# A change to a kernel

A Trainium2 kernel in Tile. Each change is traced through the code before it is run; then its result is given, and at the end why.

## The inputs

From the reference program:

~~~python
D_MODEL = 1024
BATCH = 1
SEQ = 256
DEPTH = 2
N_MIXERS = 2
Q_BLOCK = 128
ROPE_THETA = 10000.0
NORM_EPS = 1e-6
DIFF_HEAD_DIM = 64
DIFF_HEADS = D_MODEL // (2 * DIFF_HEAD_DIM)
DIFF_QK_WIDTH = DIFF_HEADS * 2 * DIFF_HEAD_DIM
DIFF_V_DIM = 2 * DIFF_HEAD_DIM
DIFF_V_WIDTH = DIFF_HEADS * DIFF_V_DIM
MLA_NOPE = 128
MLA_ROPE = 64
MLA_QK_DIM = MLA_NOPE + MLA_ROPE
MLA_V = 128
MLA_HEADS = D_MODEL // MLA_V
MLA_Q_LORA = 3 * D_MODEL // 8
MLA_KV_LORA = D_MODEL // 4
MLA_A_WIDTH = MLA_Q_LORA + MLA_KV_LORA + MLA_ROPE
N_GROUPS = 8
EXPERTS_PER_GROUP = 8
N_EXPERTS = N_GROUPS * EXPERTS_PER_GROUP
TOP_K = 2
EXPERT_FF = D_MODEL // 4
kernel_name = "hybrid_diffattn_mla_hiermoe"
_drawn_inputs = setup_inputs
def setup_inputs(seed: int = 0) -> dict:
    key = jax.random.key(seed)
    ks = iter(jax.random.split(key, 40))
    nd = (DEPTH + 1) // 2
    nm = DEPTH // 2
    def nrm(shape, scale):
        return jax.random.normal(next(ks), shape, jnp.float32) * scale
    def gain(shape):
        return 1.0 + nrm(shape, 0.05)
    D = D_MODEL
    return {
        "x": nrm((BATCH, SEQ, D), 1.0),
        "attn_norm": gain((DEPTH, D)),
        "ffn_norm": gain((DEPTH, D)),
        "diff_w_in": nrm((nd, D, 2 * DIFF_QK_WIDTH + DIFF_V_WIDTH), D ** -0.5),
        "diff_q_norm": gain((nd, DIFF_HEAD_DIM)),
        "diff_k_norm": gain((nd, DIFF_HEAD_DIM)),
        "diff_lambda_q1": nrm((nd, DIFF_HEAD_DIM), 0.1),
        "diff_lambda_k1": nrm((nd, DIFF_HEAD_DIM), 0.1),
        "diff_lambda_q2": nrm((nd, DIFF_HEAD_DIM), 0.1),
        "diff_lambda_k2": nrm((nd, DIFF_HEAD_DIM), 0.1),
        "diff_subln": gain((nd, DIFF_V_DIM)),
        "diff_w_out": nrm((nd, DIFF_V_WIDTH, D), DIFF_V_WIDTH ** -0.5),
        "mla_w_a": nrm((nm, D, MLA_A_WIDTH), D ** -0.5),
        "mla_q_a_norm": gain((nm, MLA_Q_LORA)),
        "mla_kv_a_norm": gain((nm, MLA_KV_LORA)),
        "mla_w_qb": nrm((nm, MLA_Q_LORA, MLA_HEADS * MLA_QK_DIM), MLA_Q_LORA ** -0.5),
        "mla_w_kvb": nrm((nm, MLA_KV_LORA, MLA_HEADS * (MLA_NOPE + MLA_V)), MLA_KV_LORA ** -0.5),
        "mla_q_norm": gain((nm, MLA_QK_DIM)),
        "mla_k_norm": gain((nm, MLA_QK_DIM)),
        "mla_w_out": nrm((nm, MLA_HEADS * MLA_V, D), (MLA_HEADS * MLA_V) ** -0.5),
        "moe_w_group": nrm((DEPTH, D, N_GROUPS), D ** -0.5),
        "moe_b_group": nrm((DEPTH, N_GROUPS), 0.01),
        "moe_w_expert": nrm((DEPTH, D, N_EXPERTS), D ** -0.5),
        "moe_b_expert": nrm((DEPTH, N_EXPERTS), 0.01),
        "moe_w_gate": nrm((DEPTH, N_EXPERTS, D, EXPERT_FF), D ** -0.5),
        "moe_w_up": nrm((DEPTH, N_EXPERTS, D, EXPERT_FF), D ** -0.5),
        "moe_w_down": nrm((DEPTH, N_EXPERTS, EXPERT_FF, D), EXPERT_FF ** -0.5),
    }
def setup_inputs(seed=0):
    import zlib
    import numpy as np
    out = dict(_drawn_inputs(seed))
    spreads = {}
    factors = {'diff_lambda_k2': 4.276,
     'mla_q_a_norm': 5.71,
     'mla_kv_a_norm': 3.01,
     'mla_q_norm': 7.664,
     'mla_k_norm': 5.253,
     'moe_b_group': 3.861,
     'moe_b_expert': 4.061}
    for name, (base, spread) in spreads.items():
        noise = np.random.default_rng([zlib.crc32(name.encode()), seed]).standard_normal(out[name].shape)
        drawn = base * np.exp(spread * noise) if base else spread * noise
        out[name] = __import__('jax').numpy.asarray(drawn.astype(out[name].dtype))
    for name, factor in factors.items():
        out[name] = (out[name] * factor).astype(out[name].dtype)
    return out
~~~

## The kernel

This version passes the check below. Parts that the changes do not touch are left out, as marked.

~~~python
import math
from contextlib import ExitStack
from itertools import zip_longest
import concourse.bass as bass
import concourse.tile as tile
from concourse import mybir
from concourse._compat import with_exitstack
F32 = mybir.dt.float32
F32R = mybir.dt.float32r
BF = mybir.dt.bfloat16
I32 = mybir.dt.int32
U32 = mybir.dt.uint32
# ... lines 13 to 31 left out
fl1 FG10 FG11 fc fe0 fe1 fw0 fw1 fv
# ... lines 33 to 48 left out
fe1 fw0 fw1 fv
"""
ROOMS = 10
# ... lines 52 to 62 left out
):
    nc = tc.nc
    PE, ACT, DVE, POOL, SP = nc.tensor, nc.scalar, nc.vector, nc.gpsimd, nc.sync
    consts = ctx.enter_context(tc.tile_pool(name="consts", bufs=1))
    wpool = ctx.enter_context(tc.tile_pool(name="wpool", bufs=1))
    work = ctx.enter_context(tc.tile_pool(name="work", bufs=2))
    psum = ctx.enter_context(tc.tile_pool(name="psum", bufs=2, space=PSUM))
    ctx.enter_context(tc.manual_schedule(engines={mybir.EngineType.SP}))
    def psum_bank():
        return psum.tile([128, 512], F32, name="bank", bufs=8)
    def area(name, cols=2048):
        return work.tile([128, cols], F32, name="area" + name, bufs=1)
    def temp(cols):
        return work.tile([128, 512], F32, name="temp", bufs=3)[:, 0:cols]
    def val(cols):
        return work.tile([128, 512], F32, name="val", bufs=2)[:, 0:cols]
    def prob():
        return work.tile([128, 2, 384], F32, name="prob", bufs=2)
    rooms = [None] * ROOMS
# ... lines 82 to 84 left out
    renew(*range(ROOMS))
    def v(part, k, n, off=0):
        return part[:, off:off + k * n].rearrange("p (k n) -> p k n", k=k)
# ... lines 88 to 99 left out
    def expert_room(layer, e, part):
        return RING[layer][(3 * (e // 2) + (2 if part == "d" else e % 2)) % ROOMS]
    def load_expert(layer, e, parts, cuts=1, only=None):
        for c in range(cuts) if only is None else [only]:
            for part in parts:
                i = expert_room(layer, e, part)
                if part == "d":
                    ns = slice(1024 // cuts * c, 1024 // cuts * (c + 1))
                    SP.dma_start(v(half(i, e % 2), 2, 1024)[:, :, ns], pk(moe_w_down[layer, e], 2)[:, :, ns])
                else:
                    ks = slice(8 // cuts * c, 8 // cuts * (c + 1))
                    w = {"g": moe_w_gate, "u": moe_w_up}[part]
                    SP.dma_start(v(half(i, part == "u"), 8, 256)[:, ks], pk(w[layer, e], 8)[:, ks])
    def load_unit(layer, n):
        pair, j = divmod(n, 3)
        if pair < 31:
            if j < 2:
                load_expert(layer, 2 * pair + j, "gu")
            else:
                for e in (2 * pair, 2 * pair + 1):
                    if e != 6:
                        load_expert(layer, e, "d")
        elif pair == 31:
            for c in range(4 * (j > 0)):
                for e in (62, 63):
                    load_expert(layer, e, "gu" if j == 1 else "d", 4, c)
        elif layer == 0 and n - 96 < len(latent_loads):
# ... lines 127 to 141 left out
    def load_pack(src, layout, eng):
        cols = sum(n for _, n in layout)
        t = temp(cols) if layout is ONCE else consts.tile([128, cols], F32, name=f"pack{len(packs)}")
# ... lines 145 to 155 left out
    def packed(name):
        for t, layout in zip(packs, (EARLY, ONCE, LATE)):
            at = 0
            for n, cols in layout:
                if n == name:
                    return t[:, at:at + cols]
                at += cols
# ... lines 163 to 166 left out
    ACT.preload_act_table_set("natural_log_exp_and_others")
    jp = work.tile([128, 512], I32, name="temp", bufs=3)[:, 0:128]
# ... lines 169 to 184 left out
    start.enter_context(tc.manual_schedule(engines={e.engine for e in (PE, ACT, DVE, POOL, SP)}))
# ... lines 186 to 198 left out
    columns = consts.tile([128, 4], F32, name="columns")
    gg, nlam, gs = (columns[:, j:j + 1] for j in range(3))
# ... lines 201 to 210 left out
        def step(name):
            def add(f):
                steps[name] = f
            return add
# ... lines 215 to 220 left out
    def rsqrt_mean(r, ss, n, sq=None, plus=None, times=None, split=False):
        cols = r.shape[1]
        var = work.tile([128, 8], F32, name="var")[:, 0:cols]
        t = work.tile([128, 8], F32, name="newt")[:, 0:cols]
# ... lines 225 to 229 left out
        def first():
# ... lines 231 to 237 left out
        if split == 2:
            return first, newton
        first()
# ... lines 241 to 243 left out
    def all_manual():
        return tc.manual_schedule(engines={e.engine for e in (PE, ACT, DVE, POOL, SP)})
    def square_x(tb):
        ss = work.tile([128, 1], F32, name="ss", bufs=2)
        ACT.activation(work.tile([128, D], BF, name="temp", bufs=3), xs[:, tb, :], AF.Square, accum_out=ss)
        return ss
    def turn_x(tb, kk, by):
        tp = psum_bank().rearrange("p (k t) -> p k t", k=4)
        for k in range(4):
            PE.transpose(tp[:, k, :], xs[:, tb, 4 * kk + k::8] if by == 8 else xs[:, tb, 512 * kk + 128 * k:512 * kk + 128 * k + 128], ident)
        return tp
    def gained(dst, tp, gain, k0, n):
        DVE.tensor_tensor(dst, tp, gain[:, k0:k0 + n, None].to_broadcast([128, n, dst.shape[2]]), op=OP.mult)
    def norm_steps(step, layer, hi, lo):
# ... lines 258 to 272 left out
        def columns(tb, kk):
            t, sl = {}, (slice(None), slice(4 * kk, 4 * kk + 4), slice(128 * tb, 128 * tb + 128))
            @step(f"I{tb}{kk}")
            def _():
                t["T"] = turn_x(tb, kk, (8, 1)[layer])
            @step(f"ig{tb}{kk}")
            def _():
                t["x"] = temp(512).rearrange("p (k t) -> p k t", k=4)
                gained(t["x"], t["T"], g_norm[:, layer, :], 4 * kk, 4)
            step(f"ih{tb}{kk}")(lambda: ACT.copy(hi[sl], t["x"]))
            for c, eng in (("il", DVE), ("ip", POOL)):
                step(f"{c}{tb}{kk}")(lambda eng=eng: eng.tensor_tensor(lo[sl], t["x"], hi[sl].bitcast(F32), op=OP.subtract))
        for tb in range(2):
            block(tb)
            for kk in range(2):
                columns(tb, kk)
        return rr
    def piece_steps(step):
        def pieces(name, hi, lo, w):
            for c, f in (("h", ACT.copy), ("j", POOL.tensor_copy)):
# ... lines 293 to 296 left out
    def out_steps(steps, step, products):
        done = {}
        def piece(name, n):
            @step(f"{name}{n}")
            def _():
                if name not in done:
                    done[name] = products[name]()
                steps[f"{name.lower()}{n}"] = done[name][n](later=True)
# ... lines 305 to 307 left out
    def split(hi, lo, src, eng):
        ACT.copy(hi, src)
        eng.tensor_tensor(lo, src, hi.bitcast(F32), op=OP.subtract)
    W_LO_LAST, X_LO_LAST = ((1, 0), (0, 0), (0, 1)), ((0, 0), (0, 1), (1, 0))
    HI_FIRST = ((0, 0), (1, 0), (0, 1))
    def mm3(out, a, b, last=True, first=True, order=W_LO_LAST):
        n = 3 * len(a)
        j = 0
        for x_, w_ in order:
            for k in range(len(a)):
                PE.matmul(out, a[k][x_].bitcast(F32R), b[k][w_].bitcast(F32R), start=first and j == 0,
                          stop=last and j == n - 1)
                j += 1
    def out_proj(o, h0, b, order=W_LO_LAST):
        def piece(tb, nh, later=False):
            acc = psum_bank()
            ts, ns = slice(128 * tb, 128 * tb + 128), slice(512 * nh, 512 * nh + 512)
            mm3(acc, [(o[0][:, h0 + h, ts], o[1][:, h0 + h, ts]) for h in range(len(b))],
                [(hi[:, ns], lo[:, ns]) for hi, lo in b], order=order)
# ... lines 327 to 354 left out
    def diff_attention():
# ... lines 356 to 360 left out
        def lambdas():
            DVE.tensor_mul(gg, g_nope[:, 0:1], g_nope[:, 1:2])
            lt = temp(128).rearrange("p (l d) -> p l d", l=2)
# ... lines 364 to 371 left out
        def wv(slot):
            return v(slot[0], 8, 512), v(slot[1], 8, 256)
        steps, step = step_book()
# ... lines 375 to 382 left out
        def pair(i):
            s = {}
            qk = spare[:, 0:1024].rearrange("p (b s d) -> p b s d", b=2, s=8)
            for c, name in enumerate("qkv"):
                cs = slice(0, 256) if c == 2 else slice(256 * c, 256 * c + 256)
                def part(at, ks, c=c, cs=cs):
                    return lambda: wv(at)[c == 2][:, ks, cs]
                for n, ks in (("vw"[j], slice(4 * j, 4 * j + 4)) for j in range(2)) if name + str(i) == "v0" else [(name, slice(0, 8))]:
                    pieces(f"{n}{i}", part(rh, ks), part(rl, ks), part((rooms[i], half(6 + i // 2, i % 2)), ks))
# ... lines 392 to 396 left out
            def product(tb, c, out):
# ... lines 398 to 400 left out
                mm3(out, [(hi[:, k, ts], lo[:, k, ts]) for k in range(8)],
                    [(w[0][:, k, cs], w[1][:, k, cs]) for k in range(8)],
                    order=HI_FIRST if i + tb < 1 and c == 2 else W_LO_LAST if c < 2 else X_LO_LAST)
            for tb in range(2):
# ... lines 405 to 417 left out
                def _(t=t):
                    t["sq"] = temp(512).rearrange("p (s d) -> p s d", s=8)
# ... lines 420 to 427 left out
                def _(tb=tb, t=t):
# ... lines 429 to 431 left out
                    t["rot"] = temp(512).rearrange("p (a s d) -> p a s d", a=2, s=4)
# ... lines 433 to 444 left out
                def _(tb=tb, t=t):
                    t["T"] = psum_bank().rearrange("p (j t) -> p j t", j=4)
                    for j in range(4):
                        PE.transpose(t["T"][:, j, :], qk[:, tb, 2 * j:2 * j + 2, :], ident)
                step(f"t{i}{tb}")(lambda t=t, ts=ts: ACT.copy(T[:, :, ts], t["T"]))
            for h in range(2):
                t = s.setdefault(("h", h), {})
                @step(f"S{i}{h}")
                def _(h=h, t=t):
                    t["s"] = banks = [psum_bank()[:, 0:384] for _ in range(2)]
                    for j in range(2):
                        PE.matmul(diagonal(banks[j]), ident_b, maskb, start=True, stop=False, skip_group_check=True)
                    for tb in range(2):
                        for j in range(2):
                            at = slice(64 * j, 64 * j + 64)
                            PE.matmul(banks[j][:, SPAN[tb]], T[at, h, 128 * tb:128 * tb + 128], T[at, 2 + h, 0:128 * tb + 128],
# ... lines 461 to 477 left out
                def _(t=t):
                    t["A"] = psum_bank().rearrange("p (j t) -> p j t", j=4)
                    for j in range(3):
                        PE.transpose(t["A"][:, j, :], t["e"][0][:, 0, 128 * j:128 * j + 128], ident)
                @step(f"a{i}{h}")
                def _(t=t):
                    t["a"] = work.tile([128, 3, 128], F32, name="aT0")
                    ACT.copy(t["a"], t["A"][:, 0:3, :])
                @step(f"U{i}{h}")
                def _(h=h, t=t):
# ... lines 488 to 491 left out
                    PE.matmul(o[:, 0, h, :], aT[:, 0, :], vv[:, 0, hs], start=True, stop=True)
                    PE.matmul(o[:, 1, h, :], aT[:, 1, :], vv[:, 0, hs], start=True, stop=False)
                    PE.matmul(o[:, 1, h, :], aT[:, 2, :], vv[:, 1, hs], start=False, stop=True)
            @step(f"g{i}")
            def _():
                s["o4"] = s["o"].rearrange("p b h d -> p (b h) d")
                s["sq"] = temp(512).rearrange("p (j d) -> p j d", j=4)
# ... lines 499 to 507 left out
            def _():
                in_turns(s["no"][1])
                s["on"] = temp(512).rearrange("p (j d) -> p j d", j=4)
                for tb in range(2):
                    j = slice(2 * tb, 2 * tb + 2)
                    DVE.tensor_tensor(s["on"][:, j, :], s["o4"][:, j, :], s["ro"][:, j, None].to_broadcast([128, 2, 128]),
                                      op=OP.mult)
            @step(f"O{i}")
            def _():
                s["O"] = psum_bank().rearrange("p (b h t) -> p b h t", b=2, h=2)
                for tb in range(2):
                    for h in range(2):
                        PE.transpose(s["O"][:, tb, h, :], s["on"][:, 2 * tb + h, :], ident)
            def turned(tb):
                hs, ts = slice(2 * (i % 2), 2 * (i % 2) + 2), slice(128 * tb, 128 * tb + 128)
                return [t[:, hs, ts] for t in (oA if i < 2 else both["B"])], s["O"][:, tb]
            @step(f"oh{i}")
            def _():
                if i == 2:
                    both["B"] = halves(area("B"))
                for tb in range(2):
                    (h, _), o = turned(tb)
                    ACT.activation(h, o, AF.Copy, scale=gs)
            @step(f"ol{i}")
            def _():
                for tb in range(2):
                    (h, l), o = turned(tb)
# ... lines 535 to 537 left out
        pair_b = {h: [v(part, 2, 1024, off) for off in (0, 2048)] for h, part in ((0, rh[0]), (2, rl[0]))}
# ... lines 539 to 548 left out
        def again(i, *loads):
            renew(i)
            for e, part in loads:
                load_expert(0, e, part)
# ... lines 553 to 555 left out
        for name, e, part in (("Ld1", 1, "d"), ("Ld2", 2, "d"), ("Ld3", 3, "d"), ("Ld0", 0, "d"), ("Le3", 3, "gu"),
                              ("Lg4", 4, "g"), ("Lu4", 4, "u")):
            step(name)(lambda e=e, part=part: load_expert(0, e, part))
        step("Ld45")(lambda: again(8, (4, "d"), (5, "d")))
        step("Le1")(lambda: again(1, (1, "gu")))
        step("Le2")(lambda: again(2, (2, "gu")))
        step("Le5")(lambda: again(4, (5, "gu")))
        out_steps(steps, step, {
            "X": lambda: out_proj(oA, 0, [(ha[0][:, h], ha[1][:, h]) for h in range(4)]),
            "Y": lambda: out_proj(both["B"], 0, heads_b(0)),
            "Z": lambda: out_proj(both["B"], 2, heads_b(2), order=X_LO_LAST)})
        step("Le0")(lambda: load_expert(0, 0, "gu"))
        step("Le6")(lambda: again(5, (6, "gu")))
        front = Front(0, step)
        idle = psum_bank()
        for name, n in (("warm0", 28), ("warm1", 12), ("warm2", 12)):
            @step(name)
            def _(n=n):
                for _ in range(n):
                    PE.matmul(idle[:, 0:128], ones_b, ones_b, start=True, stop=True)
# ... lines 576 to 578 left out
        return front
    def latent_attention():
        scale = 192 ** -0.5
        steps, step = step_book()
# ... lines 583 to 599 left out
        step("table")(lambda: ACT.preload_act_table_set("natural_log_exp_and_others"))
# ... lines 601 to 610 left out
        def latents(tb):
            s, ts = {}, slice(128 * tb, 128 * tb + 128)
            def down(c):
                @step(f"D{c}{tb}")
                def _():
                    out = s[c] = psum_bank()[:, 0:(384, 320)[c]]
                    mm3(out, [(hi[:, k, ts], lo[:, k, ts]) for k in range(8)],
                        [tuple(t[:, k % 4] for t in w_a[c][k // 4]) for k in range(8)], order=HI_FIRST)
            for c in range(2):
                down(c)
            @step(f"ua{tb}")
            def _():
                s["ss"] = work.tile([128, 2], F32, name="ssa4")
                s["sq"] = temp(512)
                ACT.activation(s["sq"][:, 0:384], s[0], AF.Square, scale=384 ** -0.5, accum_out=s["ss"][:, 0:1])
            @step(f"ub{tb}")
            def _():
                sq = temp(512)
# ... lines 629 to 644 left out
            def _():
                r1, pe, rot = rr[tb][:, 0:1], s[1][:, 256:320], temp(64)
# ... lines 647 to 651 left out
            def turn_c(name, j0, n, at, g):
                t, sl = {}, (slice(None), slice(j0, j0 + n))
                @step(f"C{name}{tb}")
                def _():
                    t["T"] = psum_bank().rearrange("p (k t) -> p k t", k=4)[:, 0:n, :]
                    for k in range(n):
                        PE.transpose(t["T"][:, k, :], s["c"][:, at][:, k::n], ident)
                @step(f"c{name}{tb}")
                def _():
                    t["c"] = temp(128 * n).rearrange("p (k t) -> p k t", k=n)
                    gained(t["c"], t["T"], g, 0, n)
                step(f"ch{name}{tb}")(lambda: ACT.copy(c_hi[sl][:, :, ts], t["c"]))
# ... lines 664 to 669 left out
        turned = half(8, 0)[:, 0:1536].rearrange("p (a j t) -> p a j t", a=2, j=3)
# ... lines 671 to 675 left out
        def pair(i):
# ... lines 677 to 685 left out
            def block(tb):
# ... lines 687 to 694 left out
                def _():
                    ps = psum_bank()[:, 0:384]
                    mm3(ps, [(c_hi[:, k, ts], c_lo[tb][:, k, :]) for k in range(3)],
                        [tuple(w[:, k, q_at(i)] for w in wq) for k in range(3)])
                    t["q"] = ps.rearrange("p (h d) -> p h d", h=2)
                @step(f"qs{i}{tb}")
                def _():
                    t["sq"] = temp(384).rearrange("p (h d) -> p h d", h=2)
                    ACT.activation(t["sq"], t["q"], AF.Square)
                step(f"qc{i}{tb}")(lambda: ACT.copy(q(), t["q"][:, :, 0:128]))
# ... lines 705 to 715 left out
                def _():
                    pe, rot = t["q"][:, :, 128:192], temp(128).rearrange("p (h d) -> p h d", h=2)
# ... lines 718 to 723 left out
                def _():
                    ps = psum_bank()
                    mm3(ps, [(c_hi[:, 3 + k, ts], c_lo[tb][:, 3 + k, :]) for k in range(2)],
                        [tuple(w[:, k, kv_at(i)] for w in wk) for k in range(2)])
                    t["k"] = ps.rearrange("p (h c d) -> p h c d", h=2, c=2)
                @step(f"ks{i}{tb}")
                def _():
                    t["ksq"] = temp(256).rearrange("p (h d) -> p h d", h=2)
                    ACT.activation(t["ksq"], t["k"][:, :, 0, :], AF.Square)
                step(f"kv{i}{tb}")(lambda: ACT.copy(values()[:, tb, 2 * i:2 * i + 2, :], t["k"][:, :, 1, :]))
# ... lines 734 to 746 left out
                def turn(c, a):
                    @step(f"T{c}{i}{tb}")
                    def _():
                        tp = t["T" + c] = psum_bank().rearrange("p (j t) -> p j t", j=4)[:, 0:3, :]
                        for j in range(3):
                            PE.transpose(tp[:, j, :], qk_all()[:, a, tb, 128 * j:128 * j + 128], ident)
# ... lines 753 to 755 left out
                def _():
                    DVE.tensor_scalar(turned[:, 0, 0:2, ts], t["Tq"][:, 0:2, :], gg, None, op0=OP.mult)
                    DVE.tensor_copy(turned[:, 0, 2, ts], t["Tq"][:, 2, :])
                step(f"tk{i}{tb}")(lambda: ACT.copy(turned[:, 1, :, ts], t["Tk"]))
# ... lines 760 to 762 left out
            def _():
                qT, kT = turned[:, 0], turned[:, 1]
                banks = s["s"] = [psum_bank()[:, 0:384] for _ in range(2)]
                for h in range(2):
                    PE.matmul(diagonal(banks[h]), ident_b, maskb, start=True, stop=False, skip_group_check=True)
                for tb in range(2):
                    for h in range(2):
                        PE.matmul(banks[h][:, SPAN[tb]], qT[:, h, 128 * tb:128 * tb + 128], kT[:, h, 0:128 * tb + 128],
                                  start=False, stop=False, skip_group_check=True)
                for tb in range(2):
                    for h in range(2):
                        at = slice(64 * h, 64 * h + 64)
                        PE.matmul(banks[h][:, SPAN[tb]], qT[at, 2, 128 * tb:128 * tb + 128], kT[at, 2, 0:128 * tb + 128],
# ... lines 776 to 788 left out
            def head(h):
                @step(f"A{i}{h}")
                def _():
                    tp = s["A", h] = psum_bank().rearrange("p (j t) -> p j t", j=4)[:, 0:3, :]
                    for j in range(3):
                        PE.transpose(tp[:, j, :], s["e"][0][:, h, 128 * j:128 * j + 128], ident)
                @step(f"a{i}{h}")
                def _():
                    s["a", h] = work.tile([128, 3, 128], F32, name="aT0")
                    ACT.copy(s["a", h], s["A", h])
                @step(f"U{i}{h}")
                def _():
# ... lines 801 to 803 left out
                    PE.matmul(o[:, h, :], vv[0][:, 0, 2 * i + h, :], pT[:, 0:2, :], start=True, stop=False,
                              skip_group_check=True)
                    PE.matmul(o[:, h, 128:256], vv[0][:, 1, 2 * i + h, :], pT[:, 2, :], start=False, stop=True,
# ... lines 807 to 811 left out
            def _():
                if i % 2 == 0:
                    oT[i // 2] = halves(area("BA"[i // 2]))
                ACT.copy(oT[i // 2][0][:, hs, :], s["o"])
# ... lines 816 to 819 left out
        pair_b = {h: [v(part, 2, 1024, off) for off in (0, 2048)] for h, part in ((0, rh[0]), (2, rl[0]))}
# ... lines 821 to 836 left out
        for name, e, part in (("Le0", 0, "gu"), ("Ld0", 0, "d"), ("Ld1", 1, "d"), ("Ld2", 2, "d"), ("Ld3", 3, "d"),
                              ("Ld4", 4, "d"), ("Ld5", 5, "d"), ("Lg1", 1, "g"), ("Lu1", 1, "u"), ("Lg2", 2, "g"),
                              ("Lu2", 2, "u")):
            step(name)(lambda e=e, part=part: load_expert(1, e, part))
        def again(i, e):
            renew(i)
            load_expert(1, e, "gu")
        for e, i in ((3, 4), (4, 5), (5, 2), (6, 3)):
            step(f"Le{e}")(lambda e=e, i=i: again(i, e))
        out_steps(steps, step, {
            "X": lambda: out_proj(oT[0], 0, [(ha[0][:, h], ha[1][:, h]) for h in range(4)]),
            "Y": lambda: out_proj(oT[1], 0, [[t[:, j] for t in pair_b[0]] for j in range(2)]),
            "Z": lambda: out_proj(oT[1], 2, [[t[:, j] for t in pair_b[2]] for j in range(2)], order=X_LO_LAST)})
        front = Front(1, step)
        with all_manual():
            for name in ORDER1.split():
                steps[name]()
        return front
    def small(name, cols, dt=F32):
        return work.tile([128, cols], dt, name=name, bufs=2)
    class Front:
        def __init__(self, layer, step):
            self.layer = layer
            self.gain, self.block_gain = g_norm[:, 2 + layer, :], g_norm[:, 4 + layer, :]
            self.oh = work.tile([128, 2, 64], BF, name="oh", bufs=1)
            self.pos = work.tile([128, 2, 64], BF, name="pos", bufs=1)
            self.wt = work.tile([128, 2, 64], F32, name="wt", bufs=1)
            self.tb = [dict(), dict()]
            self.hT = self.xn = None
            step("areas")(self.areas)
            for tb in range(2):
                for h in range(2):
                    step(f"fs{tb}{h}")(lambda tb=tb, h=h: self.square(tb, h))
                def at(name, f, *args, tb=tb):
                    step(f"{name}{tb}" + "".join(map(str, args)))(lambda: f(tb, *args))
                for name, f in (("fr", self.mean), ("fx", self.power), ("fn", self.newton),
                                ("fg", self.groups), ("fq", self.experts), ("fy", self.rows), ("FP", self.places),
                                ("fp", self.positions),
                                ("fl", self.select), ("fw", self.weights)):
                    at(name, f)
                for kk in range(2):
                    for name, f in (("FT", self.turn), ("ft", self.gained), ("fa", self.gained_act), ("FR", self.router),
                                    ("FG", self.gather)):
                        at(name, f, kk)
            for kk in range(2):
# ... lines 882 to 888 stand in the diff
            self.d6 = area("AB"[self.layer])
            SP.dma_start(v(self.d6, 2, 1024), pk(moe_w_down[self.layer, 6], 2))
        def turn(self, tb, kk):
            self.tb[tb]["T", kk] = turn_x(tb, kk, 1)
        def gained(self, tb, kk):
            gained(self.hT[:, 4 * kk:4 * kk + 4, 128 * tb:128 * tb + 128], self.tb[tb]["T", kk], self.block_gain, 4 * kk, 4)
        def gained_act(self, tb, kk):
            for k in range(4):
                ACT.activation(self.hT[:, 4 * kk + k, 128 * tb:128 * tb + 128], self.tb[tb]["T", kk][:, k, :], AF.Copy,
                               scale=self.block_gain[:, 4 * kk + k:4 * kk + k + 1])
        def square(self, tb, h):
            s = self.tb[tb]
            if "ss" not in s:
                s["ss"] = work.tile([128, 2], F32, name="ss2")
            ACT.activation(temp(512), xs[:, tb, 512 * h:512 * h + 512], AF.Square, accum_out=s["ss"][:, h:h + 1])
        def mean(self, tb):
            s = self.tb[tb]
            s["r"] = work.tile([128, 1], F32, name="rf")
            s["n"] = rsqrt_mean(s["r"], s["ss"][:, 0:1], D, plus=s["ss"][:, 1:2], split=2)
        def power(self, tb):
            self.tb[tb]["n"][0]()
        def newton(self, tb):
            in_turns(self.tb[tb]["n"][1])
        def router(self, tb, kk):
            if kk == 0:
                self.tb[tb]["pg"] = psum_bank()
            for k in range(4 * kk, 4 * kk + 4):
                PE.matmul(self.tb[tb]["pg"][:, 0:72], self.hT[:, k, 128 * tb:128 * tb + 128], w_rt[:, k, :],
                          start=k == 0, stop=k == 7)
        def groups(self, tb):
            s = self.tb[tb]
            s["lg"], s["not"], s["g8"], s["e8"] = small("lg", 72), small("notg", 8), small("g8", 8), small("e8", 8)
            s["two"] = small("two", 128, BF).rearrange("p (j e) -> p j e", j=2)
            idx = small("idx", 8, U32)
            DVE.scalar_tensor_tensor(s["lg"], s["pg"][:, 0:72], s["r"], b_rt[:, self.layer, :], op0=OP.mult, op1=OP.add)
# ... lines 924 to 951 left out
        def rows(self, tb):
            if self.xn is None:
                self.xn = area("BA"[self.layer]).rearrange("p (b k t) -> p b k t", b=2, k=8)
            ACT.activation(self.xn[:, tb].rearrange("t k p -> t p k"),
                           xs[:, tb, :].rearrange("t (p k) -> t p k", k=8), AF.Copy, scale=self.tb[tb]["r"])
        def places(self, tb):
            oh, pp = self.oh, psum_bank()
            if tb == 1:
                PE.matmul(pp[:, 0:64], ones_b, oh[:, 0, :], start=True, stop=False)
            PE.matmul(pp[:, 0:64], later, oh[:, tb, :], start=tb == 0, stop=True)
            if tb == 1:
                for j in range(2):
                    PE.matmul(pp[:, 64:128], ones_b, oh[:, j, :], start=j == 0, stop=j == 1)
                self.counts = pp[:, 64:128]
            self.tb[tb]["pp"] = pp[:, 0:64]
        def positions(self, tb):
            if tb == 0:
                self.sel = val(512).rearrange("p (j b t) -> p j b t", j=2, b=2)
                self.selT = val(512).rearrange("p (j b t) -> p j b t", j=2, b=2)
                self.xg = area("C").rearrange("p (k j t) -> p k j t", k=8, j=2)
                self.first = Gather(self, 0)
            DVE.scalar_tensor_tensor(self.pos[:, tb, :], self.tb[tb]["pp"], 1.0, self.oh[:, tb, :], op0=OP.add, op1=OP.mult)
        def select(self, tb):
            self.first.places(0, 0, slice(tb, tb + 1))
        def gather(self, tb, kk):
            self.first.step(tb, kk)
        def ways(self):
            self.path = work.tile([128, 1], I32, name="path", bufs=1)
            at = temp(20)
            most, code, top = at[:, 0:16], at[:, 16:17], at[:, 17:18]
# ... lines 982 to 986 left out
            DVE.tensor_copy(self.path, code)
    class Gather:
        def __init__(self, front, j):
            self.front, self.sel, self.xg = front, front.sel[:, j], front.xg[:, :, j, :]
            self.ps = {}
        def by_expert(self, x, turn, tb=slice(0, 2)):
            return x[:, tb, 4 * turn:4 * turn + 4, None].to_broadcast([128, tb.stop - tb.start, 4, SLOTS])
        def places(self, turn, rnd, tb=slice(0, 2)):
            shape = [128, tb.stop - tb.start, 4, SLOTS]
            DVE.tensor_tensor(self.sel[:, tb].rearrange("p b (e t) -> p b e t", e=4),
                              slot_no[:, None, None, SLOTS * rnd:SLOTS * rnd + SLOTS].to_broadcast(shape),
                              self.by_expert(self.front.pos, turn, tb), op=OP.is_equal)
        def step(self, tb, kk):
            if kk not in self.ps:
                self.ps[kk] = psum_bank().rearrange("p (k t) -> p k t", k=4)
            for k in range(4):
                PE.matmul(self.ps[kk][:, k, :], self.front.xn[:, tb, 4 * kk + k, :], self.sel[:, tb, :],
                          start=tb + k == 0, stop=tb == 1, skip_group_check=True)
        def end(self, kk):
            gained(self.xg[:, 4 * kk:4 * kk + 4, :], self.ps[kk], self.front.gain, 4 * kk, 4)
        def rest(self):
            for kk in range(2):
                for tb in range(2):
                    self.step(tb, kk)
                self.end(kk)
        def weighted(self, turn, into=None):
            dst, src = (x.rearrange("p b (e t) -> p b e t", e=4) for x in (self.sel if into is None else into, self.sel))
            DVE.tensor_tensor(dst, src, self.by_expert(self.front.wt, turn), op=OP.mult)
        def turned(self, sel=None):
            tp = psum_bank()[:, 0:256].rearrange("p (b t) -> p b t", b=2)
            for tb in range(2):
                PE.transpose(tp[:, tb, :], (self.sel if sel is None else sel)[:, tb, :], ident)
            return tp
    def moe(layer, front):
        if layer == 0:
            SP.dma_start(w_rt, router[1])
            for tb in range(2):
                rope_tables(1, tb)
        def free(units):
            state["free"] = state["free"] | set(units)
            while order[state["next"]] - ROOMS in state["free"]:
                load_unit(layer, order[state["next"]])
                state["next"] += 1
        def weights_of(g, e, n, part):
# ... lines 1031 to 1049 stand in the diff
            ACT.activation(sil, gu[:, 0:256], AF.Silu)
            if weight is None:
                DVE.tensor_mul(hid, sil, gu[:, 256:512])
            else:
                DVE.scalar_tensor_tensor(hid, sil, weight, gu[:, 256:512], op0=OP.mult, op1=OP.mult)
            tp = psum_bank()
            for k in range(2):
                PE.transpose(tp[:, 128 * k:128 * k + 128], hid[:, k::2], ident)
            hdT = work.tile([128, 3, 128], F32, name="aT0")[:, 0:2, :]
            ACT.copy(hdT.rearrange("p k t -> p (k t)"), tp[:, 0:256])
# ... lines 1060 to 1066 stand in the diff
                for k in range(2):
                    for c, w in enumerate(ws):
# ... lines 1069 to 1075 stand in the diff
            if layer == 1:
                SP.dma_start(out[0, 128 * tb:128 * tb + 128, ns], xs[:, tb, ns])
        xg, sel, selT = front.xg, front.sel, front.selT
        LAST = 15
# ... lines 1080 to 1092 stand in the diff
            for n, t in enumerate(ts):
                (ACT.copy, DVE.tensor_copy)[n](t, y[n])
            return ts
        def back(ts, rows):
            for t, ns in zip(ts, columns(2)):
                for tb in range(2):
                    acc = psum_bank()
                    PE.matmul(acc, rows[:, tb, :], t, start=True, stop=True)
                    add(tb, ns, acc)
        def back_last(y, n, rows):
            w = y[n].shape[1]
            both = prob().rearrange("p a t -> p (a t)")[:, 0:2 * w].bitcast(F32R).rearrange("p (c n) -> p c n", c=2)
            split(both[:, 0], both[:, 1], y[n], DVE)
            for tb in range(2):
                acc = psum_bank()[:, 0:w]
                for j in range(2):
# ... lines 1109 to 1122 stand in the diff
            wl = small("wl", 4)
            for tb in range(2):
                for kk in range(2):
                    ps = psum_bank().rearrange("p (k t) -> p k t", k=4)
                    for k in range(4):
                        PE.transpose(ps[:, k, :], front.xn[:, tb, 4 * kk + k, :], ident)
                    gained(xg[:, 4 * kk:4 * kk + 4, (t + 1) % 2, :], ps, front.gain, 4 * kk, 4)
                es = slice(4 * t, 4 * t + 4)
# ... lines 1131 to 1163 stand in the diff
                hdT = hidden(gu)
# ... lines 1165 to 1171 stand in the diff
    moe(0, diff_attention())
    moe(1, latent_attention())
_INS = ["x", "attn_norm", "ffn_norm", "diff_w_in", "diff_q_norm", "diff_k_norm",
        "diff_lambda_q1", "diff_lambda_k1", "diff_lambda_q2", "diff_lambda_k2",
        "diff_subln", "diff_w_out", "mla_w_a", "mla_q_a_norm", "mla_kv_a_norm",
        "mla_w_qb", "mla_w_kvb", "mla_q_norm", "mla_k_norm", "mla_w_out",
        "moe_w_group", "moe_b_group", "moe_w_expert", "moe_b_expert",
        "moe_w_gate", "moe_w_up", "moe_w_down"]
_OUTS = [((1, 256, 1024), "float32")]
def rope_table():
    import numpy as np
    inv = (1.0 / (np.float32(10000.0) ** (np.arange(0, 64, 2, dtype=np.float32) / np.float32(64)))).astype(np.float32)
    ang = np.arange(256, dtype=np.float32)[:, None] * inv[None, :]
    return np.stack([np.cos(ang), np.sin(ang)], 1).astype(np.float32)
def laid_out(inputs):
    import numpy as np
    def by_feature(a, k):
        return np.moveaxis(a.reshape(-1, 128, k), 1, 0).reshape(128, -1)
    def by_block(a):
        return np.moveaxis(a.reshape(-1, 8, 128), 2, 0).reshape(128, -1)
    def to_all(*rows):
        return np.concatenate([np.broadcast_to(r.reshape(1, -1), (128, r.size)) for r in rows], 1)
    g = {n: np.asarray(inputs[n]) for n in _INS}
    parts = {
        "norms": np.concatenate([by_feature(g["attn_norm"][:1], 8), by_block(g["attn_norm"][1:]),
                                 by_feature(g["ffn_norm"], 8), by_block(g["ffn_norm"])], 1),
        "rope": np.moveaxis(rope_table().reshape(2, 128, 64), 1, 0).reshape(128, 128),
        "diff_qk": to_all(g["diff_q_norm"], g["diff_k_norm"]),
        "lambdas": to_all(*(g["diff_lambda_" + n] for n in ("q1", "k1", "q2", "k2"))),
        "subln": g["diff_subln"].reshape(128, 1),
        "q_a": g["mla_q_a_norm"].reshape(128, 3),
        "kv_a": g["mla_kv_a_norm"].reshape(128, 2),
        "nope": np.stack([g["mla_q_norm"][0, :128], g["mla_k_norm"][0, :128]], 1),
        "router_bias": to_all(*(g["moe_b_" + n][l] for l in range(2) for n in ("group", "expert"))),
        "mla_qk": to_all(g["mla_q_norm"][0, 128:], g["mla_k_norm"][0, 128:]),
    }
    r = {"x": g["x"]}
    r["early"] = np.concatenate([parts[n] for n, _ in EARLY], 1)
    r["once"] = np.concatenate([parts[n] for n, _ in ONCE], 1)
    r["late"] = np.concatenate([parts[n] for n, _ in LATE], 1)
# ... lines 1212 to 1216 left out
def kernel(**inputs):
# ... lines 1218 to 1225 left out
    for name, a in laid_out(inputs).items():
        arrays[f"in_{name}_dram"] = a
        args.append(nc.dram_tensor(f"in_{name}_dram", a.shape, _mybir.dt.from_np(a.dtype), kind="ExternalInput").ap())
    for i, (shape, dtype) in enumerate(_OUTS):
        dt = _mybir.dt.from_np(_np.dtype(dtype))
        args.append(nc.dram_tensor(f"out_{i}_dram", shape, dt, kind="ExternalOutput").ap())
# ... lines 1232 to 1236 left out
~~~

## The check

Each version is built for the chip and then run in the instruction-level simulator with its race detector on. The run must end, and the outputs must be finite and agree with the reference within bounds. A version can fail by a data race, a semaphore race, a deadlock, NaN or inf, wrong values, a read of memory that it has not written, or a refusal by the build. The simulator fills memory that was never written with NaN and refuses most reads of bytes that still belong to an earlier tile. Tile gives a tile its slot at its first write; tiles of one tag take their slots in the order in which the code first writes them, while other ready work may be reordered; a deadlock over slots is found when the kernel is built. The race detector takes semaphore waits and drains, with what follows from them, as order. Queue order serves between TensorE's matmuls and transposes, except in the row-tile case below; on another engine it does not order a compute instruction's write after an earlier compute instruction's read, whatever the distance. It also counts as data races, when nothing orders them, two engines on one PSUM bank and 32-partition quadrant, reads included; two matmuls from different row tiles of one tiling mode into one bank and quadrant; and two Pool instructions in which different Q7 cores both read or both write the same 16 partitions, the cores being counted from each operand's start partition. A wait on an engine's compute instruction covers its earlier compute instructions. Most reads of SBUF or PSUM bytes last written under another tensor's name are refused, padding included.

## Change 1, to the kernel above

~~~diff
--- before.py
+++ after.py
@@ -882,7 +882,7 @@
                 step(f"fe{kk}")(lambda kk=kk: self.first.end(kk))
             step("Ld6")(self.load)
             step("fc")(self.ways)
-            step("fv")(lambda: self.first.weighted(0))
+            step("fv")(lambda: (self.first.weighted(0), ACT.preload_act_table_set("silu_and_others")))
         def areas(self):
             self.hT = area("AB"[self.layer]).rearrange("p (k t) -> p k t", k=8)
         def load(self):
@@ -1031,19 +1031,15 @@
             return [front.d6 if (x, part) == (6, "d") else
                     half(expert_room(layer, x, part), x % 2) if part == "d" else rooms[expert_room(layer, x, part)]
                     for x in range(8 * g + e, 8 * g + e + n)]
-        def gate_up(g, x, ws, pairs):
+        def units(g, pairs, part):
+            return {3 * (4 * g + j) + c for j in pairs for c in ((2,) if part == "d" else (0, 1))}
+        def gate_up(x, ws):
             M = 128 // len(ws)
             gu = psum_bank()
             ws = [w.rearrange("p (a k f) -> p a k f", a=2, k=8) for w in ws]
-            units = [3 * (4 * g + j) + c for j in pairs for c in range(2)]
-            piecewise = g == 0 and units and order[state["next"]] == units[0] + ROOMS
             for k in range(8):
                 for c, w in enumerate(ws):
                     PE.matmul(gu[M * c:M * c + M], x(k, slice(M * c, M * c + M)), w[:, :, k, :], start=k == 0, stop=k == 7)
-                if k % 2 and piecewise:
-                    load_expert(layer, units[0] // 3 * 2 + 7, "gu", 4, k // 2)
-            state["next"] += bool(piecewise)
-            free(units)
             return gu
         def hidden(gu, weight=None):
             sil, hid = temp(256), temp(256)
@@ -1060,7 +1056,7 @@
             return hdT
         def columns(parts):
             return [slice(1024 // parts * n, 1024 // parts * (n + 1)) for n in range(parts)]
-        def down(g, y, cols, hdT, ws, first, last, pairs, between=lambda n: None):
+        def down(y, cols, hdT, ws, first, last, between=lambda n: None):
             M = 128 // len(ws)
             ws = [v(w, 2, 1024) for w in ws]
             for n, ns in enumerate(cols):
@@ -1069,7 +1065,6 @@
                         PE.matmul(y[n][M * c:M * c + M], hdT[:, k, M * c:M * c + M], w[:, k, ns],
                                   start=first and k == 0, stop=last and k == 1, skip_group_check=True)
                 between(n)
-            free(3 * (4 * g + j) + 2 for j in pairs)
         def add(tb, ns, acc):
             DVE.tensor_add(xs[:, tb, ns], xs[:, tb, ns], acc)
         def stored(tb, ns):
@@ -1080,13 +1075,13 @@
         def halves_of(t):
             h = t % 2
             return t // 2, 4 * h, (2 * h, 2 * h + 1)
-        def into(t, j, pairs=()):
+        def into(t, j):
             g, e, _ = halves_of(t)
-            return gate_up(g, lambda k, at: xg[:, k, j, at], weights_of(g, e, 4, "g"), pairs)
-        def out_of(t, hdT, parts=2, pairs=(), between=lambda y, n: None):
+            return gate_up(lambda k, at: xg[:, k, j, at], weights_of(g, e, 4, "g"))
+        def out_of(t, hdT, parts=2, between=lambda y, n: None):
             g, e, _ = halves_of(t)
             y = [psum_bank()[:, 0:1024 // parts] for _ in range(parts)]
-            down(g, y, columns(parts), hdT, weights_of(g, e, 4, "d"), True, True, pairs, lambda n: between(y, n))
+            down(y, columns(parts), hdT, weights_of(g, e, 4, "d"), True, True, lambda n: between(y, n))
             return y
         def taken(y, tile_of):
             ts = [tile_of() for _ in y]
@@ -1109,14 +1104,20 @@
                     PE.matmul(acc, rows[:, tb, :], both[:, j], start=j == 0, stop=j == 1)
                 add(tb, slice(w * n, w * n + w), acc)
                 stored(tb, slice(w * n, w * n + w))
-        def second(t):
+        def second(t, multiplied):
             this = Gather(front, (t + 1) % 2)
             this.places(t, 1)
             this.rest()
             this.weighted(t)
             gu = into(t, (t + 1) % 2)
             ACT.copy(selT[:, t % 2], this.turned())
-            y = out_of(t, hidden(gu))
+            hdT = hidden(gu)
+            with tc.If(path >> 16) as more:
+                long_way(t)
+                multiplied()
+            with more.Else():
+                multiplied()
+            y = out_of(t, hdT)
             back(taken(y, lambda: temp(512)), selT[:, t % 2])
         def long_way(t):
             g, e, _ = halves_of(t)
@@ -1131,33 +1132,43 @@
                 DVE.scalar_tensor_tensor(wl, front.pos[:, tb, es], 2 * SLOTS + 0.5, front.wt[:, tb, es], op0=OP.is_gt, op1=OP.mult)
                 y = [psum_bank() for _ in range(2)]
                 for j in range(4):
-                    gu = gate_up(g, lambda k, at: xg[:, k, (t + 1) % 2, at], weights_of(g, e + j, 1, "g"), ())
-                    down(g, y, columns(2), hidden(gu, wl[:, j:j + 1]), weights_of(g, e + j, 1, "d"), j == 0, j == 3, ())
+                    gu = gate_up(lambda k, at: xg[:, k, (t + 1) % 2, at], weights_of(g, e + j, 1, "g"))
+                    down(y, columns(2), hidden(gu, wl[:, j:j + 1]), weights_of(g, e + j, 1, "d"), j == 0, j == 3)
                 for n, ns in enumerate(columns(2)):
                     add(tb, ns, y[n])
         order = list(range(ROOMS, 96 + 2 * ROOMS))
         order[2:8] = order[3], order[4], order[2], order[6], order[7], order[5]
         state = {"next": 0, "free": set()}
-        path = nc.values_load(front.path[0:1, 0:1], min_val=0, max_val=2 ** 17 - 1)
+        def full(t, path, done):
+            mark = dict(state)
+            def at_once():
+                state.update(mark)
+                done()
+            with tc.If((path >> t) & 1, preferred_fallthrough_block=True, label=f"full{layer}_{t}") as more:
+                second(t, at_once)
+            with more.Else():
+                at_once()
+                if t < LAST:
+                    tc.mark_branch_hint_location(f"full{layer}_{t + 1}", "LikelyTaken", engines=[PE.engine])
         this, ts = front.first, None
         with tc.manual_schedule(engines={e.engine for e in (PE, ACT, DVE)}):
             for t in range(LAST + 1):
-                pairs = halves_of(t)[2]
-                with tc.If((path >> t) & 1):
-                    second(t)
-                    with tc.If(path >> 16):
-                        long_way(t)
+                g, _, pairs = halves_of(t)
                 if t == LAST:
+                    full(t, path, lambda: None)
                     back(ts, selT[:, (t + 1) % 2])
                     rows, weight = temp(256).bitcast(F32R).rearrange("p (b t) -> p b t", b=2), small("sums", 1)
                     this.weighted(t, sel[:, (t + 1) % 2])
                     ACT.copy(rows, this.turned())
                     DVE.tensor_reduce(weight, this.turned(sel[:, (t + 1) % 2]), axis=AX.XY, op=OP.add)
-                    gu = into(t, t % 2, pairs)
-                    y = out_of(t, hidden(gu, weight), 4, pairs, lambda y, n: back_last(y, n - 1, rows) if n else None)
+                    y = out_of(t, hidden(into(t, t % 2), weight), 4, lambda y, n: back_last(y, n - 1, rows) if n else None)
                     back_last(y, 3, rows)
+                    free(units(g, pairs, "gu") | units(g, pairs, "d"))
                     break
-                gu = into(t, t % 2, pairs)
+                gu = into(t, t % 2)
+                if t == 0:
+                    path = nc.values_load(front.path[0:1, 0:1], min_val=0, max_val=2 ** 17 - 1)
+                full(t, path, lambda: free(units(g, pairs, "gu")))
                 ACT.copy(selT[:, t % 2], this.turned())
                 if t:
                     back(ts, selT[:, (t + 1) % 2])
@@ -1165,7 +1176,8 @@
                 this = Gather(front, (t + 1) % 2)
                 this.places(t + 1, 0)
                 this.rest()
-                y = out_of(t, hdT, 2, pairs)
+                y = out_of(t, hdT)
+                free(units(g, pairs, "d"))
                 ts = taken(y, lambda: prob().rearrange("p a t -> p (a t)")[:, 0:512])
                 if t + 1 < LAST:
                     this.weighted(t + 1)
~~~

### Trace

1. Hunks, in order.
 - `fv` gains `ACT.preload_act_table_set("silu_and_others")` after `self.first.weighted(0)`: the ACT table only.
 - `units(g, pairs, part)` is new; `gate_up` loses its piecewise load, its `state["next"]` bump and `free(units)`.
 - `down` loses `g`, `pairs` and its `free`.
 - `into` and `out_of` lose `pairs`.
 - `second(t, multiplied)` forms `hdT` early, then a nested If/Else runs `long_way` and `multiplied`, then `out_of` and `back`. Tags touched: `bank` (8), `aT0` (2), `temp` (3).
 - `long_way`: call signatures only.
 - `full(t, path, done)`: If/Else with a state snapshot, with SP loads into rooms inside the branches.
 - Main loop: `into(t, t % 2)` now precedes `full`; `path` is loaded at t = 0 after the first `into`; `free` is called explicitly.

2. Table preload. Is another function needed after it and before the first Silu? `fv` stands last in the printed ends of both step orders. What follows in `moe` on ACT is copies and `AF.Silu` in `hidden`. The Trainium skill's ScalarE page says cheap functions such as copy and identity are in every set, so a copy under this set is right. Layer 1 has its own `table` step, which preloads the natural-log set again. `rope_tables` in layer 0 is left out; the tables it reads come from the host as cosine and sine. The set name is of the shipped pattern, but no line proves it.

3. Names and arguments. `gate_up(x, ws)` is called in `into` and in `long_way` with two arguments. `down(y, cols, hdT, ws, first, last, between)` is called in `out_of` with the lambda last, and in `long_way` with six arguments. `second` reads `path` by closure; `moe` assigns it at t = 0 before `full(0, ...)` is called. The lambda over `g, pairs` runs within its own trip. The parameter `units` in `free` shadows the function harmlessly.

4. Snapshot. `mark = dict(state)` is shallow; could `free` mutate the saved set? `state["free"] = state["free"] | set(units)` makes a new set, so `mark` keeps the old one. In a trip below LAST, `at_once` runs three times while tracing: after `long_way`, in the inner Else, in the outer Else. Each restores `mark` and then issues the same loads, so exactly one copy runs on any path and the Python state after the If is the same.

5. Load order by hand. `order` begins 10, 11, 13, 14, 12, 16, 17, 15, 18.
 - t = 0, gu frees {0, 1, 3, 4}: loads 10, 11, 13, 14; 12 needs 2. After down, {2, 5}: loads 12; 16 needs 6.
 - t = 1, gu frees {6, 7, 9, 10}: loads 16, 17, 15; 18 needs 8. Down frees {8, 11}: 18 to 21.
 - t = 2, gu frees {12, 13, 15, 16}: 22, 23. Down: 24 to 27.
 - t = 14, gu frees {84, 85, 87, 88}: 94, 95. Down frees {86, 89}: 96 to 99.
 - t = 15 frees 90 to 95 after the last product: 100 to 105. `order` has 106 entries, and the next entry, 106, needs 96, which is never freed, so the index is in range.
 
 Unit 10 is pair 3, j = 1: expert 7 "gu", the load the removed piecewise code made at t = 0. Units from 96 up, whose loads are partly left out, are issued outside every If, so the triple tracing does not touch them.

6. Do branch loads overwrite weights still needed? At t = 0 the loads write ring places 0, 1, 3, 4, which `into(0, 0)`, the second's `into` and `long_way`'s `gate_up` all read before `multiplied()`. The d places 2 and 5 are read later, by the second's `out_of` and the main one, and are freed only after the latter. At t = 1, unit 15 goes to place 5, whose down was at t = 0. At t = 2, units 22 and 23 go to places 2 and 3, held by units 12 and 13, just multiplied. On each path the DMA follows its readers in program order, and Tile adds the wait.

7. Are weights present in time? t = 1 needs units 6 to 11: 6 to 9 are initial, 10 and 11 come in t = 0's branches. t = 2 needs 12 to 17, all issued by t = 1's gu stage. t = 3 needs 18 to 23, issued by t = 2's gu stage. No SP load waits on a product that itself needs a later SP load, so no cycle forms. A reader after the If has a writer in each branch; Tile must merge these, and it claims all semaphores.

8. `aT0` slots. The second's `hdT` now lives across `long_way`, which calls `hidden` eight times. Does a two-slot tag run out? `hdT` keeps one slot until `out_of`. Each `long_way` tile takes the other: `gate_up`, `hidden`, `down` follow in that order per j, so the tile of j is released by `down` before j + 1's copy needs it. Slots come from a free pool, not by strict rotation, so one slot serves all eight. The main `hdT` is made after `full`, so no third tile is held.

9. `temp` and `prob`. The second's `sil` and `hid` are last read by the transposes and the multiply before the nested If, so `long_way`'s two fit in three. `taken` in the second then holds two. The main `ts` are two `prob` tiles, held across `full` as before; only `back_last` also takes `prob`, after `back(ts, ...)`. At LAST, `rows` is made after `full`; `rows`, `sil` and `hid` make three.

10. PSUM. The main `gu` bank now stays live across `full` for t < 15. The peak in `long_way` is main `gu`, two `y`, one `gu`, one `tp`: five of eight. In the second's `rest` it is main `gu` plus two. After `full`: `gu`, `turned`, then `acc`. No bank is shared by two live tiles, so a held sum cannot lose its bits to another `start`.

11. Data across the reorder. Main `into` reads `xg[..., t % 2]`; the second writes `xg` and `sel` at (t + 1) % 2 and `selT[:, t % 2]`. The main `this.turned()` reads `sel[:, t % 2]`, untouched, and then overwrites `selT[:, t % 2]` after the second's `back` has read it. The `selT[:, (t + 1) % 2]` that `back(ts, ...)` needs is not written in `full`. `long_way` rewrites `xg` at (t + 1) % 2 only after the second's `into(t, ...)` consumed it. The main code of trip t rebuilds that half for the next trip by `places(t + 1, 0)` and `rest`, after `full`. Sums into `xs` commute; at LAST all of them precede `stored`.

12. `path`. `front.path` is written by `DVE.tensor_copy(self.path, code)` in `fc`, well before the load. Shifts up to 16 lie inside `max_val`.

13. Empty branches. At t = 15 `done` does nothing, so the inner and outer Else are empty. The Else follows its If directly, as required. The hint names `full{layer}_{t + 1}`, which exists for every t < 15. How the builder treats an empty Else or the hint is not printed.

14. Weighing. No memory, slot, value or order fault follows from the printed lines. The riskiest new access is the SP load of a gu room inside a branch while the other branch carries its own copy; `state.update(mark)` and the place of `multiplied()` after the last gu reader close it. What remains is builder behaviour with DMAs in branches and with empty ones. The forecast is a pass.

Verdict before the run: it passes the check (chance of passing: 79 in 100).

### Result

The version deadlocked.

~~~text
DeadlockException: Deadlock detected!
Tile bank_1944 (needed by I-1932, BassTileConditionalBlock from kernel.py::1147) is waiting for a slot of tag 'bank' (without tag= or offset=, a tile's tag is its name) of pool 'psum' (bufs=8); only 1 of that tag's slots is held (by bank_1885), but this control-flow block can't start until as many are free as its body uses.
If the tiles on a line above must be live at the same time, raise bufs= for their tag or give some of them another tag.
  line 1244, in kernel: with _tile.TileContext(nc) as tc:
~~~

## Trying a fix

The block at line 1147 wants slots of tag `bank` for its body; bank_1885 holds one of 8, so the body counts as using all 8. `second` and `long_way` make far more than eight banks, although step 10 finds only five live at once. The moved `gu = into(t, t % 2)` likely is bank_1885: `hidden(gu)` reads it only after `full`. The same slip stands at the inner If: `second` holds `hdT`, one of two `aT0` slots, while `long_way` makes eight more. A repair that keeps the body's banks as they are must leave `bank` empty at the outer If and enough `aT0` slots at both. Running the main `hidden` first frees `gu`; `long_way` taking its `hdT` from `temp` leaves one `aT0` each for the main and the second product, without more memory.

~~~diff
--- before.py
+++ after.py
@@ -1042,5 +1042,5 @@
                     PE.matmul(gu[M * c:M * c + M], x(k, slice(M * c, M * c + M)), w[:, :, k, :], start=k == 0, stop=k == 7)
             return gu
-        def hidden(gu, weight=None):
+        def hidden(gu, weight=None, brief=False):
             sil, hid = temp(256), temp(256)
             ACT.activation(sil, gu[:, 0:256], AF.Silu)
@@ -1052,5 +1052,8 @@
             for k in range(2):
                 PE.transpose(tp[:, 128 * k:128 * k + 128], hid[:, k::2], ident)
-            hdT = work.tile([128, 3, 128], F32, name="aT0")[:, 0:2, :]
+            if brief:
+                hdT = temp(256).rearrange("p (k t) -> p k t", k=2)
+            else:
+                hdT = work.tile([128, 3, 128], F32, name="aT0")[:, 0:2, :]
             ACT.copy(hdT.rearrange("p k t -> p (k t)"), tp[:, 0:256])
             return hdT
@@ -1134,5 +1137,5 @@
                 for j in range(4):
                     gu = gate_up(lambda k, at: xg[:, k, (t + 1) % 2, at], weights_of(g, e + j, 1, "g"))
-                    down(y, columns(2), hidden(gu, wl[:, j:j + 1]), weights_of(g, e + j, 1, "d"), j == 0, j == 3)
+                    down(y, columns(2), hidden(gu, wl[:, j:j + 1], True), weights_of(g, e + j, 1, "d"), j == 0, j == 3)
                 for n, ns in enumerate(columns(2)):
                     add(tb, ns, y[n])
@@ -1166,5 +1169,5 @@
                     free(units(g, pairs, "gu") | units(g, pairs, "d"))
                     break
-                gu = into(t, t % 2)
+                hdT = hidden(into(t, t % 2))
                 if t == 0:
                     path = nc.values_load(front.path[0:1, 0:1], min_val=0, max_val=2 ** 17 - 1)
@@ -1173,5 +1176,4 @@
                 if t:
                     back(ts, selT[:, (t + 1) % 2])
-                hdT = hidden(gu)
                 this = Gather(front, (t + 1) % 2)
                 this.places(t + 1, 0)
~~~

At the outer If no bank is live, and the main `hdT` holds one `aT0` while the body makes one: two of two. The inner body makes no `aT0`. Its `temp` tiles, three per product, find all three slots free, since `sil` and `hid` of `second` are already read. `sil` is dead before the next product needs its slot. The remaining risk is how the builder counts a body's slots, and DMAs or empty branches inside the blocks; a pass is likelier. Chance of passing: 77 in 100.

The patched version passed the check.

The pass confirms that no `bank` crosses the outer If any longer, and that one `aT0` beside the held one suffices; it was not run on a chip. The patch cures the fault for the check and keeps the early `into` and the loads in the branches. It gives up the products of `back` between `into` and `hidden`. The `temp` hunk, which the outer If needs too now that the main `hdT` is held there, was not tested alone.

## Why change 1 failed

A Tile conditional is scheduled as one discrete unit, so slots that its body still has to take have to be free before it starts. Inside a `manual_schedule` region that orders its readers' engines, as here, a tile written before the block and read after it cannot give its slot back first: its release needs instructions behind the block, while the block waits for the slot.

The kernel before the change ran the If ahead of `gu = into(...)`, when the previous result had already been copied into `prob` tiles, a tag the body does not use. Its `long_way` came after `back` in `second`, so no `hdT` crossed the inner If either.

On a chip. The build stops while the instructions are being ordered, so no program exists and nothing reaches a chip.

The trace in hindsight. Step 10 went wrong. It noted that "The main `gu` bank now stays live across `full`", then counted "five of eight". That is a peak of simultaneously live tiles, as if the body drew slots one by one while it ran. Counting the `psum_bank()` calls in `second` alone gives eleven: two in `rest`, `gu`, `turned`, `tp`, two `y` and four `acc`. Seven slots were free. The order of `into`, `full` and `hidden` was printed.

Step 8 reasons the same way: "one slot serves all eight" assumes drawing while inside the inner block. By the message's rule that is likely a second deadlock, but no run showed it: the first run stopped at the outer block, and the patched version has `long_way` take no `aT0`.

Step 7's "no cycle forms" covered only weight loads, not slots. Step 14's "No memory, slot, value or order fault follows from the printed lines" rests on steps 8 and 10 and is false for slots.

To carry over. When a Tile conditional or code around it is moved, list every tile written before it and used after it but not in it, and compare the slots that these leave in each tag with what the whole body uses (at most all of the tag's slots), because the block waits for those slots before starting. A peak count inside the body does not settle it.
